# A change to a kernel

A Trainium2 kernel in raw Bass for eight cores. Each change is traced through the code before it is run; then its result is given, and at the end why.

## The inputs

From the reference program:

~~~python
D_MODEL = 1024
BATCH = 8
SEQ = 2048
DEPTH = 1
DEC_BATCH = 128
DEC_SEQ = 1
PAST_LEN = 16384
PAGE_SIZE = 128
MIX_WIDTH = D_MODEL
POOL_WINDOWS = (2, 4, 8, 16)
POOL_GROUPS = len(POOL_WINDOWS)
POOL_WIDTH = MIX_WIDTH // 2
POOL_GC = POOL_WIDTH // POOL_GROUPS
POOL_HIST = max(POOL_WINDOWS) - 1
CONV_WIDTH = MIX_WIDTH - POOL_WIDTH
CONV_HEADS = 8
CONV_K = 3
IN_COLS = POOL_WIDTH + 3 * CONV_WIDTH
D_FF = 2816
PLE_DIM = 256
EPS = 1e-6
kernel_name = "hybrid_pool_shortconv_convffn_step"
def setup_inputs(seed: int = 0) -> dict:
    key = jax.random.key(seed)
    ks = iter(jax.random.split(key, 32))
    f32 = jnp.float32
    nrm = lambda shape, s=1.0: (jax.random.normal(next(ks), shape, f32) * s)
    gain = lambda shape: 1.0 + 0.05 * jax.random.normal(next(ks), shape, f32)
    return {
        "x_prompt": nrm((BATCH, SEQ, D_MODEL)),
        "x_sample": nrm((DEC_BATCH, DEC_SEQ, D_MODEL)),
        "state_pool": nrm((DEPTH, DEC_BATCH, POOL_HIST, POOL_WIDTH)),
        "state_conv": nrm((DEPTH, DEC_BATCH, CONV_K - 1, CONV_WIDTH)),
        "state_ffn": nrm((DEPTH, DEC_BATCH, CONV_K - 1, 2 * D_FF)),
        "p_prompt": nrm((DEPTH, BATCH, SEQ, PLE_DIM)),
        "p_sample": nrm((DEPTH, DEC_BATCH, DEC_SEQ, PLE_DIM)),
        "g_mix": gain((DEPTH, D_MODEL)),
        "w_in": nrm((DEPTH, D_MODEL, IN_COLS), D_MODEL ** -0.5),
        "w_pool": nrm((DEPTH, POOL_GROUPS, POOL_GC, POOL_GC), POOL_GC ** -0.5),
        "pool_scale": gain((DEPTH, POOL_WIDTH)),
        "conv_w": nrm((DEPTH, CONV_K, CONV_WIDTH), CONV_K ** -0.5),
        "conv_b": nrm((DEPTH, CONV_WIDTH), 0.02),
        "w_out": nrm((DEPTH, MIX_WIDTH, D_MODEL), MIX_WIDTH ** -0.5),
        "g_ffn": gain((DEPTH, D_MODEL)),
        "w_up": nrm((DEPTH, D_MODEL, 2 * D_FF), D_MODEL ** -0.5),
        "ffn_conv_w": nrm((DEPTH, CONV_K, 2 * D_FF), CONV_K ** -0.5),
        "ffn_conv_b": nrm((DEPTH, 2 * D_FF), 0.02),
        "w_down": nrm((DEPTH, D_FF, D_MODEL), D_FF ** -0.5),
        "g_ple": gain((DEPTH, D_MODEL)),
        "w_ple_gate": nrm((DEPTH, D_MODEL, D_MODEL), D_MODEL ** -0.5),
        "w_ple_proj": nrm((DEPTH, PLE_DIM, D_MODEL), PLE_DIM ** -0.5),
        "g_final": gain((D_MODEL,)),
    }
~~~

## The kernel

This version passes the check below. Parts that the changes do not touch are left out, as marked.

~~~python
import numpy as np
from contextlib import ExitStack
import concourse.bass as bass
import concourse.mybir as mybir
from concourse.bass_utils import run_bass_kernel_spmd
F32 = mybir.dt.float32
F32R = mybir.dt.float32r
AF = mybir.ActivationFunctionType
ALU = mybir.AluOpType
NCORES = 8
NPROMPT = 2048
NS = 16
BW = 416
BN = (416, 416, 416, 408, 408)
# ... lines 15 to 17 left out
NPR_LAST = BN[LASTB] - NS
# ... lines 19 to 28 left out
NW = 10
WCOL = 1024
NUNIT = 102
NRS = 5
EPS = 1e-6
GM, GF, GP, GFIN, PSC, CW, CB, FW, FB, NV = 0, 8, 16, 24, 32, 36, 48, 52, 184, 228
# ... lines 35 to 43 left out
    def tick(self, *name):
        self.n += 1
        assert name not in self.at, name
        self.at[name] = self.n
        return 1
# ... lines 49 to 52 left out
class Lane:
# ... lines 54 to 56 left out
    def wait_ge(self, sem, count):
        if self.seen.get(sem.name, 0) < count:
            self.seen[sem.name] = count
            self.e.wait_ge(sem, count)
# ... lines 61 to 67 left out
    first = [(q, S) for S in up_subs(t, 0, 0) for q in range(3)] if pi == 0 else []
    rest = [(j, S) for j in range(3 if pi == 0 else j0, j1) for S in up_subs(t, pi, j)]
    return first + rest
def conv_subs(t, j):
    return SINGLES[t] if t == 1 and j == 3 else SUBS[t]
def pair_of(subs, b):
# ... lines 74 to 83 stand in the diff
FILL = {0: (1, 0, 2), 1: (2, 0, 5)}
FILL_LAST = (1, 0, 1)
PROJ_ORDER = (0, 1, 2, 4, 5, 6, 3, 7)
X4S = (4, 5, 6, 7)
GSQ = (0, 1, 2, 3, 6, 7, 0, 1)
# ... lines 89 to 100 left out
    return kind in ("ffn", "ple") and b not in (2, LASTB)
# ... lines 102 to 111 left out
class Homes:
    def __init__(self):
        self.bank, self.bank_before = {}, {}
        self.scr, self.scr_before = {}, {}
        self.root, self.root_before = {}, {}
        self.had = {}
        self.next = {"ps": 0, "scr": 0, "rs": 0}
# ... lines 119 to 121 left out
    def take_banks(self, n, *name):
        for i in list(self.cool):
            self.cool[i] -= n
            if self.cool[i] <= 0:
                del self.cool[i]
        p = self.next["ps"]
        for _ in range(16):
            if n == 2 and p % 2:
                p = (p + 1) % 8
            if not any((p + i) in self.held or (p + i) in self.cool for i in range(n)):
                break
            p = (p + 1) % 8
        else:
            raise AssertionError("banks")
        self.next["ps"] = (p + n) % 8
        self.bank[name] = p
        self.bank_before[name] = tuple(self.had.get(("ps", p + i)) for i in range(n))
        for i in range(n):
            self.had["ps", p + i] = name
        return p
    def hold_stat(self, *name):
        for c in (7, 6, 5, 4):
            if c not in self.held:
                self.held.add(c)
                self.bank[("st",) + name] = c
                self.bank_before[("st",) + name] = (self.had.get(("ps", c)),)
# ... lines 148 to 180 left out
    def walk(self):
        self.hold_stat("mix", 0)
        self.rest_stat("mix", 0)
        for t in range(2):
# ... lines 185 to 225 left out
            for bi, b in enumerate(TILES[t]):
# ... lines 227 to 230 left out
    def walk_u_weighed(self):
        for g in range(4):
            self.take_scr("row", (0, 1), g, keep=True)
        for b in TILES[0]:
            if b:
                self.hold_stat("mix", b)
            for g in range(4):
                self.take_banks(1, "u", b, g)
# ... lines 239 to 241 left out
    def walk_u(self, t):
        for bi, b in enumerate(TILES[t]):
            for g in range(4):
                self.take_scr("row", (b,), g, keep=True)
            for g in range(4):
                self.take_banks(1, "u", b, g)
# ... lines 248 to 261 left out
    def walk_conv(self, t):
# ... lines 263 to 279 left out
        for j in range(4):
            for si, S in enumerate(conv_subs(t, j)):
                nf = FILL_LAST if t == 1 and j == 3 else FILL[t]
                self.take_banks(len(S), "cg", j, S)
                self.take_scr("cg", j, S)
                self.take_banks(len(S), "hv", j, S)
# ... lines 286 to 293 stand in the diff
                        self.cool[p + i] = 8
                fill(nf[2])
        for _ in more:
            pass
    def walk_proj(self, t, kind, b):
        blks = TILES[t]
        bi = blks.index(b)
        norm = "ffn" if kind == "po" else "ple"
        if kind == "po" and b == LASTB:
# ... lines 303 to 308 stand in the diff
            if bi and oc == 3:
                self.rest_stat(norm, blks[bi - 1])
# ... lines 311 to 320 stand in the diff
        for oc in range(8):
            self.take_banks(1, "gt", b, oc)
            if bi == 0 and oc == 0 and t == 0:
                self.take_root("mix", 4)
                self.rest_stat("mix", 4)
            self.take_banks(1, "gp", b, oc)
            self.take_scr("gt", b, oc)
# ... lines 328 to 339 left out
def build_pass(found):
    nc = bass.Bass("TRN2", target_bir_lowering=False, dynamic_dma_scratch_size=2048)
    homes = Homes()
    PE, ACT, DVE, POOL = (Tally(found and found[i]) for i in range(4))
    def din(name, shape):
        return nc.dram_tensor(name, shape, F32, kind="ExternalInput").ap()
    def dout(name, shape):
        return nc.dram_tensor(name, shape, F32, kind="ExternalOutput").ap()
    xT = din("xT", [NBLK, 128, 8, BW])
    pT = din("pT", [NBLK, 128, 2, BW]).bitcast(F32R)
    vec_d = din("vec", [128, NV])
    spn_d = din("sp_need", [128, 416])
    sp_d = din("sp_in", [128, 15, 64])
    sc_d = din("sc_in", [128, 2, 64])
# ... lines 354 to 359 stand in the diff
    f_out_d = dout("f_out", [128, 44, 18])
    nps_d = dout("nps", [128, 14, 64])
    ncs_d = dout("ncs", [128, 64])
    nfs_d = dout("nfs", [128, 704])
    unit_cols = [8] * 4 + [8] * 12 + [8] * 8
# ... lines 365 to 367 left out
    assert len(unit_cols) == NUNIT
# ... lines 369 to 375 left out
    with es:
        def sb(name, shape, dt=F32):
            return es.enter_context(nc.sbuf_tensor(name, shape, dt))
# ... lines 379 to 382 left out
        WS = sb("WS", [128, NW, WCOL], F32R)
        RS = sb("RS", [128, NRS, BW])
        WP = sb("WP", [128, 4, 128], F32R)
# ... lines 386 to 394 left out
        INVC = sb("INVC", [128, 4, 16])
        UOUT = sb("UOUT", [128, 4, 31])
        COUT = sb("COUT", [128, 4, 18])
        FOUT = sb("FOUT", [128, 44, 18])
        PS = es.enter_context(nc.psum_tensor("PS", [128, 8, 512], F32))
# ... lines 400 to 407 stand in the diff
        y_out = [sem("y_out%d" % b) for b in range(LASTB)]
        y_last = [sem("y_last%d" % q) for q in range(4)]
        RAW = R[:, RSLOT[3], :, :].rearrange("p k c -> p (k c)")
        U2 = RAW[:, 0:4 * ROWW].rearrange("p (g c) -> p g c", g=4)
        X4 = SCR[:, 4:8, :, :].rearrange("p s b c -> p (s b) c")
        def vcol(c):
            return VEC[:, c:c + 1]
        def r_at(b, k):
            return R[:, RSLOT[b], k, 0:BN[b]]
        def r_wide(S, k):
            return R[:, RSLOT[S[0]]:RSLOT[S[0]] + len(S), k, 0:BN[S[0]]]
        def h_at(b, k, halo=0):
            return H[:, k, HBASE[b] - halo:HBASE[b] + BN[b]]
        def g_at(b, k):
            o = GSLOT[b] * BW
            return GB[:, k, o:o + BN[b]]
        def g_wide(S, k):
            o = GSLOT[S[0]] * BW
            return GB[:, k, o:o + len(S) * BW].rearrange("p (b c) -> p b c", b=len(S))[:, :, 0:BN[S[0]]]
        def scr(i, S, a=0, z=None):
            z = BN[S[0]] if z is None else z
            return SCR[:, i, 0:len(S), 16 + a:16 + z]
        def psv(bank, S, a=0, z=None):
            z = BN[S[0]] if z is None else z
            return PS[:, bank:bank + len(S), a:z]
        def row(S, g, a, z, bi=0, nb=1):
            if S == (2,):
                return U2[:, g:g + 1, 16 + a:16 + z]
            return SCR[:, homes.scr["row", S, g], bi:bi + nb, 16 + a:16 + z]
        def sq_at(kind, b, k):
            if (kind, b) in FOLDED:
                return place_at(kind, b, PLACE[k])
            if kind == "fin":
                o = GSLOT[b] * BW
                return GB[:, GSQ[k], o:o + BN[b]]
            return h_at(b, k)
        def place_at(kind, b, p):
            if (kind, b) == ("mix", 3):
                o = p // 2 * BW
                return GB[:, 6 + p % 2, o:o + BN[b]]
            o = (0 if kind == "mix" else GSLOT[b]) * BW
            return GB[:, GPLACE[p], o:o + BN[b]]
        def norm_in(kind, b, k):
            if (kind, b) == ("mix", 4):
                return X4[:, k, 0:BN[4]]
            return r_at(b, k)
        def root_at(kind, b):
            if (kind, b) in homes.root:
                return RS[:, homes.root[kind, b], 0:BN[b]]
            return PS[:, homes.bank["st", kind, b], 0:BN[b]]
        def stat_at(kind, b):
            return PS[:, homes.bank["st", kind, b], 0:BN[b]]
# ... lines 460 to 469 left out
        def w_at(u, nk):
            return WS[:, u % NW, 0:nk * 128].rearrange("p (k o) -> p k o", k=nk)
        def pe_program(e):
            w = Lane(e)
            ones_taken = {}
            def unit(t, u):
                i = t * NUNIT + u
                w.wait_ge(w_landed[i % NW], 16 * (i // NW + 1))
                return i
            def bank_free(name, i=0):
# ... lines 480 to 486 stand in the diff
                elif old[0] == "st":
                    w.wait_ge(dve_done, DVE("ap", *old[1:], 7))
                else:
                    w.wait_ge(dve_done, DVE(*old))
            def side_by_side(groups, b, nk, rhs, ready, halo=0, order=None, after=None, late=0):
                order = order or tuple(range(nk))
                early, half = groups[:len(groups) - late], nk // 2
                steps = [(i, early) for i in range(half)] + [(i, groups[-late:]) for i in range(half if late else 0)]
                for i, now in steps + [(i, groups) for i in range(half, nk)]:
                    k = order[i]
                    for name, S, u in now:
                        lhs = w_at(u, nk)
                        for bi, c in enumerate(S):
                            if i == 0:
                                bank_free(name, bi)
                            ready(c, k)
                            ins = e.matmul(PS[:, homes.bank[name] + bi, 0:BN[c] + halo], lhs[:, k, :], rhs(c, k),
                                           start=i == 0, stop=i == nk - 1)
                        if i == nk - 1:
                            ins.then_inc(pe_done, PE.tick(*name))
                            PE.also("unit", u)
                    if after and i in after:
                        after[i]()
            def group(name, S, u, nk, rhs, ready, halo=0, mid=None):
                lhs = w_at(u, nk)
                for bi, c in enumerate(S):
                    bank_free(name, bi)
                    for k in range(nk):
                        ready(c, k)
                        ins = e.matmul(PS[:, homes.bank[name] + bi, 0:BN[c] + halo], lhs[:, k, :], rhs(c, k),
                                       start=k == 0, stop=k == nk - 1)
                        if bi == len(S) - 1 and k == nk - 1:
                            ins.then_inc(pe_done, PE.tick(*name))
                            PE.also("unit", u)
                    if bi == 0 and mid:
                        mid()
            def ones(kind, b, n=8):
                todo = terms(kind, b)
                i = ones_taken.get((kind, b), 0)
                for what, m in todo[i:i + n]:
                    if i == 0:
                        bank_free(("st", kind, b))
# ... lines 529 to 542 left out
                    e.matmul(stat_at(kind, b), ONES[:, :], rhs, start=i == 0,
                             stop=i == len(todo) - 1).then_inc(pe_done, PE.tick("one", kind, b, i))
                    i += 1
                    if i == len(todo):
                        PE.also("stat", kind, b)
# ... lines 548 to 550 left out
            def h_ready(kind, halo=None):
                def ready(c, k):
# ... lines 553 to 555 left out
                return ready
# ... lines 557 to 561 left out
            def u_weighed_stage():
                us = [unit(0, 0)]
                for g in range(4):
                    if g:
                        us.append(unit(0, g))
                    group(("u", 0, g), (0,), us[g], 8, g_at, weighed_ready)
                side_by_side([(("u", 1, g), (1,), us[g]) for g in range(4)], 1, 8, g_at, weighed_ready)
                side_by_side([(("u", 2, g), (2,), us[g]) for g in (0, 1)], 2, 8, g_at, weighed_ready,
                             after={3: lambda: ones("mix", 1)})
                side_by_side([(("u", 2, g), (2,), us[g]) for g in (2, 3)], 2, 8, g_at, weighed_ready)
            def u_stage(t):
                ready = h_ready("mix", "hsm")
                for b in TILES[t]:
# ... lines 575 to 588 stand in the diff
                    for si, S in enumerate(conv_subs(t, j)):
                        u = 4 + 3 * j
# ... lines 591 to 598 stand in the diff
                    ones("ffn", b)
                    if t == 1:
                        ones("fin", 2)
                return ready_sums
# ... lines 603 to 622 stand in the diff
                    for q in range(2):
                        u = UP0[pi] + 2 * (j - PARTS[pi][0]) + q
                        first = pi == 0 and n == 0 and q == 0
                        group(("up", q, j, S), S, unit(t, u), 8, h_rhs(2), ready, halo=2,
                              mid=(lambda: ones("ffn", TILES[t][-1])) if first else None)
            def g_ready(t, pi):
                def ready(c, k):
                    j = PARTS[pi][0] + k
                    w.wait_ge(pool_done, POOL("g", j, pair_of(up_subs(t, pi, j), c)))
                return ready
            def down_stage(t, pi):
                ready = g_ready(t, pi)
                nk = PARTS[pi][1] - PARTS[pi][0]
                for gi, ocs in enumerate(down_groups(t)):
                    for S in SUBS[t]:
                        if gi == 0:
                            side_by_side([(("dn", pi, oc, S), S, unit(t, DN0[pi] + oc)) for oc in ocs], S, nk, g_at,
                                         ready, late=(0, 1)[t])
                        else:
                            for oc in ocs:
                                group(("dn", pi, oc, S), S, unit(t, DN0[pi] + oc), nk, g_at, ready)
                    if t == 0 and pi == 1 and gi == 2:
                        ones("mix", 3)
            def last_down_stage(t):
                ready = g_ready(t, 2)
                blks = TILES[t]
                for bi, b in enumerate(blks):
                    side_by_side([(("pd", b, oc), (b,), unit(t, DN0[2] + oc)) for oc in range(4)], b, 8, g_at, ready,
                                 after={3: lambda: ones("ple", blks[bi - 1])} if bi else None)
                    for oc in range(8):
                        if oc >= 4:
                            group(("pd", b, oc), (b,), unit(t, DN0[2] + oc), 8, g_at, ready)
                        if oc > 5 and not chained("ple", b):
                            ones("ple", b, 1)
            def gate_stage(t):
                ready = h_ready("ple")
                blks = TILES[t]
                for bi, b in enumerate(blks):
                    for oc in range(8):
                        u = GT0 + 5 * (oc // 4)
                        group(("gt", b, oc), (b,), unit(t, u + (0, 1, 3, 4)[oc % 4]), 8, h_rhs(0), ready)
# ... lines 664 to 667 left out
                        i = unit(t, u + 2)
                        wp = WS[:, i % NW, 0:1024].rearrange("p (k o) -> p k o", k=2)
                        c0 = (oc % 4) * 128
                        bank_free(("gp", b, oc))
                        w.wait_ge(act_done, ACT("half", b))
                        for k in range(2):
                            ins = e.matmul(PS[:, homes.bank["gp", b, oc], 0:BN[b]], wp[:, k, c0:c0 + 128],
                                           g_at(b, 4 + k), start=k == 0, stop=k == 1)
                        ins.then_inc(pe_done, PE.tick("gp", b, oc))
                        PE.also("unit", i)
# ... lines 678 to 698 left out
        def act_program(e):
            w = Lane(e)
            def scr_free(*name):
# ... lines 702 to 704 left out
                if old[0] in ("row", "sum0", "sum1"):
                    w.wait_ge(dve_done, DVE("sum_end", *old[1:]))
# ... lines 707 to 722 left out
            def square(kind, b, k):
# ... lines 724 to 727 left out
                elif kind == "ffn":
                    w.wait_ge(dve_done, DVE("po", b, k))
# ... lines 730 to 740 left out
                elif k >= 6 and kind == "fin":
                    if b != LASTB and k == 7:
                        w.wait_ge(dve_done, DVE("pair", kind, b, 0))
                    else:
                        w.wait_ge(pe_done, PE("one", kind, b, k - 6))
                e.activation(out=sq_at(kind, b, k), in_=norm_in(kind, b, k),
                             func=AF.Square).then_inc(act_done, ACT.tick("sq", kind, b, k))
            def close(kind, b, func=AF.Ln):
                w.wait_ge(pe_done, PE("stat", kind, b))
                e.activation(out=root_at(kind, b), in_=stat_at(kind, b), func=func, bias=EPSV[:, 0:1],
                             scale=1.0 / 1024.0).then_inc(act_done, ACT.tick("close", kind, b))
# ... lines 752 to 759 left out
            def root(kind, b):
                w.wait_ge(act_done, ACT("close", kind, b))
                e.activation(out=root_at(kind, b), in_=root_at(kind, b), func=AF.Exp,
                             scale=-0.5).then_inc(act_done, ACT.tick("root", kind, b))
# ... lines 764 to 766 left out
            def rows(b, gs):
                S, bi, halo = ((0, 1), b, 0) if b < 2 else ((b,), 0, 0 if b == 2 else 16)
                for g in gs:
                    w.wait_ge(pe_done, PE("u", b, g))
                    if b > 2:
                        scr_free("row", S, g)
                    bk = homes.bank["u", b, g]
                    e.activation(out=row(S, g, -halo, BN[b], bi), in_=PS[:, bk:bk + 1, 0:halo + BN[b]],
                                 func=AF.Copy).then_inc(act_done, ACT.tick("u", b, g))
            def weighed(b, ks):
                w.wait_ge(vec_landed, 16)
                for k in ks:
                    w.wait_ge(x_landed[X_PIECE[b][k]], 16)
                    e.activation(out=g_at(b, k), in_=r_at(b, k), func=AF.Identity,
                                 scale=vcol(GM + k)).then_inc(act_done, ACT.tick("weighed", b, k))
# ... lines 782 to 784 left out
            def close_twice(b):
                w.wait_ge(pe_done, PE("stat", "mix", b))
                e.activation(out=root_at("rows", b), in_=stat_at("mix", b), func=AF.Ln, bias=EPSV[:, 0:1],
                             scale=1.0 / 1024.0).then_inc(act_done, ACT.tick("close", "mix", b))
                w.wait_ge(act_done, ACT("close", "mix", b))
                for name, out in (("mix", stat_at("mix", b)), ("rows", root_at("rows", b))):
                    e.activation(out=out, in_=root_at("rows", b), func=AF.Exp,
                                 scale=-0.5).then_inc(act_done, ACT.tick("root", name, b))
# ... lines 793 to 802 left out
                rows(2, range(4))
                close_twice(2)
            def u_stage(t):
                for b in TILES[t]:
                    rows(b, range(4))
# ... lines 808 to 818 stand in the diff
                        n = BN[S[0]]
                        CG, CV = homes.scr["cg", j, S], homes.scr["cv", j, S]
                        scr_free("cg", j, S)
                        w.wait_ge(pe_done, PE("cg", j, S))
                        e.activation(out=scr(CG, S, -2), in_=psv(homes.bank["cg", j, S], S, 0, n + 2),
                                     func=AF.Copy).then_inc(act_done, ACT.tick("cg", j, S))
                        scr_free("cv", j, S)
                        w.wait_ge(vec_landed, 16)
# ... lines 827 to 834 stand in the diff
                    if bi:
# ... lines 836 to 845 stand in the diff
                for j, S in up_order(t, pi):
                    n = BN[S[0]]
                    for q in range(2):
                        c = j + 22 * q
                        bk, A = homes.bank["up", q, j, S], homes.scr["up", q, j, S]
                        scr_free("up", q, j, S)
                        w.wait_ge(pe_done, PE("up", q, j, S))
                        if LASTB in S:
                            e.activation(out=FOUT[:, c, :], in_=PS[:, bk + S.index(LASTB), NPR_LAST:n + 2],
                                         func=AF.Copy).then_inc(act_done, ACT.tick("fout", c))
                        e.activation(out=scr(A, S), in_=psv(bk, S, 2, n + 2), func=AF.Identity,
                                     scale=vcol(FW + 88 + c),
                                     bias=vcol(FB + c)).then_inc(act_done, ACT.tick("up", q, j, S))
                    A = homes.scr["up", 0, j, S]
                    w.wait_ge(dve_done, DVE("up", 0, j, S))
                    e.activation(out=scr(A, S), in_=scr(A, S), func=AF.Silu).then_inc(act_done, ACT.tick("silu", j, S))
            def half(b):
                v = GB[:, 4:6, GSLOT[b] * BW:GSLOT[b] * BW + BN[b]]
                w.wait_ge(p_landed[b], 16)
                e.activation(out=v, in_=v, func=AF.Copy, scale=0.5).then_inc(act_done, ACT.tick("half", b))
            def last_down_stage(t):
                blks = TILES[t]
                load_ln(0)
                for bi, b in enumerate(blks):
                    if bi:
                        close("ple", blks[bi - 1])
                    for oc in range(8):
# ... lines 873 to 877 left out
                        if bi == len(blks) - 1 and oc == 4:
                            half(blks[0])
            def gate_stage(t):
                blks = TILES[t]
                for bi, b in enumerate(blks):
                    for oc in range(8):
# ... lines 884 to 887 left out
                        scr_free("gt", b, oc)
                        w.wait_ge(pe_done, PE("gt", b, oc))
                        e.activation(out=scr(homes.scr["gt", b, oc], (b,)), in_=psv(homes.bank["gt", b, oc], (b,)),
                                     func=AF.Tanh, scale=0.5).then_inc(act_done, ACT.tick("gt", b, oc))
# ... lines 892 to 895 left out
                        if oc == 6 and b != blks[-1]:
                            half(blks[bi + 1])
                        if bi and oc == 0:
                            square("fin", blks[bi - 1], 7)
                        if bi and t == 0 and oc == 2:
                            close("fin", blks[bi - 1], AF.Identity)
# ... lines 902 to 921 left out
        def dve_program(e):
            w = Lane(e)
            def scr_free(*name):
# ... lines 925 to 927 left out
                if old[0] in ("row", "sum0", "sum1"):
                    w.wait_ge(dve_done, DVE("sum_end", *old[1:]))
# ... lines 930 to 950 left out
            def apply(kind, b, k):
                w.wait_ge(vec_landed, 16)
                w.wait_ge(act_done, ACT("root", kind, b))
                if kind == "mix" and b > 2:
                    w.wait_ge(pe_done, PE("gt", b - 3, 7))
# ... lines 956 to 1009 left out
            def weighed(b, ks):
                w.wait_ge(vec_landed, 16)
# ... lines 1012 to 1045 left out
            def conv_stage(t):
# ... lines 1047 to 1050 left out
                for j in range(4):
                    for S in conv_subs(t, j):
# ... lines 1053 to 1055 left out
                        w.wait_ge(act_done, ACT("cg", j, S))
                        w.wait_ge(pe_done, PE("hv", j, S))
# ... lines 1058 to 1076 left out
                        w.wait_ge(pe_done, PE("bg", j, S))
# ... lines 1078 to 1082 left out
            def add_r(*name):
                kind, b, oc = name
                w.wait_ge(pe_done, PE(*name))
# ... lines 1086 to 1127 left out
            def state_bases():
# ... lines 1129 to 1134 left out
                w.wait_ge(state_landed, 48)
# ... lines 1136 to 1158 left out
            def down_stage(t, pi):
                for gi, ocs in enumerate(down_groups(t)):
                    for S in SUBS[t]:
                        for oc in ocs:
                            w.wait_ge(pe_done, PE("dn", pi, oc, S))
# ... lines 1164 to 1172 left out
            def gate_stage(t):
                blks = TILES[t]
                for bi, b in enumerate(blks):
# ... lines 1176 to 1190 left out
                    for oc in range(8):
                        T = homes.scr["gt", b, oc]
                        w.wait_ge(act_done, ACT("gt", b, oc))
                        w.wait_ge(pe_done, PE("gp", b, oc))
                        e.scalar_tensor_tensor(out=scr(T, (b,)), in0=scr(T, (b,)), scalar=1.0,
                                               in1=psv(homes.bank["gp", b, oc], (b,)), op0=ALU.add,
# ... lines 1197 to 1199 left out
                        if (b, oc) == (LASTB, 7):
                            w.wait_ge(dve_done, DVE("gp", b, oc))
                            e.tensor_tensor(out=r_at(b, oc), in0=SCR[:, T, 0, 16:16 + BN[b]], in1=r_at(b, oc),
# ... lines 1203 to 1214 left out
            for t in range(2):
# ... lines 1216 to 1218 left out
                proj_stage(t, "po", "ffn")
# ... lines 1220 to 1226 left out
        def pool_program(e):
            w = Lane(e)
            sent = [0]
            def weights(n):
                for _ in range(n):
                    i = sent[0]
                    if i == NUNIT * len(TILES):
# ... lines 1234 to 1242 stand in the diff
                    if (p, q) in ADD_SQ:
                        w.wait_ge(act_done, ACT("sq", kind, b, ADD_SQ[p, q]))
                    for before in ADD_AFTER.get((p, q), ()):
                        if kind == "fin" and before in DVE_ADDS:
                            w.wait_ge(dve_done, DVE("pair", kind, b, DVE_ADDS.index(before)))
# ... lines 1248 to 1251 left out
            def conv_stage(t):
# ... lines 1253 to 1255 left out
                def some(n):
                    for _ in range(n):
# ... lines 1258 to 1264 left out
                        if left[g] == 0:
                            S = (LASTB,)
                            w.wait_ge(act_done, ACT("u", LASTB, g))
                            e.tensor_copy(out=UOUT[:, g, :], in_=row(S, g, NPR_LAST - 15, BN[LASTB])[:, 0, :]
                                          ).then_inc(pool_done, POOL.tick("uout", g))
                for j in range(4):
                    for S in conv_subs(t, j):
                        nf = FILL_LAST if t == 1 and j == 3 else FILL[t]
                        some(nf[0])
                        if LASTB in S:
                            o = 16 + NPR_LAST
                            w.wait_ge(dve_done, DVE("hv", j, S))
                            e.tensor_copy(out=COUT[:, j, :],
                                          in_=SCR[:, homes.scr["cg", j, S], S.index(LASTB), o - 2:16 + BN[LASTB]]
# ... lines 1279 to 1281 left out
            def pairs_stage(t, kind):
                blks = TILES[t]
                for bi, b in enumerate(blks):
# ... lines 1285 to 1291 left out
                    for oc in range(8):
# ... lines 1293 to 1303 left out
                        if t == 0 and kind == "ple":
                            fold("mix", 4, *{(1, 5): ((0, 1),),
                                             (2, 3): ((4, 5), (1, 3))}.get((bi, oc), ()))
                        if bi == len(blks) - 1 and oc > 3:
                            weights(1)
                    if kind == "ple":
                        o = GSLOT[b] * BW
                        w.wait_ge(pe_done, PE("pd", b, 7))
                        e.dma_start(out=GB[:, 4:6, o:o + BW], in_=pT[b]).then_inc(p_landed[b], 16)
            def up_stage(t, pi):
                order = up_order(t, pi)
# ... lines 1315 to 1326 left out
            def gate_stage(t):
                blks = TILES[t]
                for bi, b in enumerate(blks):
                    for oc in range(8):
                        if (b, oc) != (LASTB, 7):
                            w.wait_ge(dve_done, DVE("gp", b, oc))
                            e.tensor_tensor(out=r_at(b, oc), in0=SCR[:, homes.scr["gt", b, oc], 0, 16:16 + BN[b]],
                                            in1=r_at(b, oc), op=ALU.add).then_inc(pool_done, POOL.tick("r", b, oc))
                        if t == 0 and bi == 1 and oc == 0:
                            w.wait_ge(pe_done, PE("gt", 0, 7))
# ... lines 1337 to 1358 left out
            e.dma_start(out=VEC[:, :], in_=vec_d).then_inc(vec_landed, 16)
# ... lines 1360 to 1362 left out
            s0 = homes.scr["row", (0, 1), 0]
            assert all(homes.scr["row", (0, 1), g] == s0 + g for g in range(4))
            e.memset(SCR[:, s0:s0 + 4, 0, 0:16], 0.0).then_inc(pool_done, POOL.tick("history", 0))
            for g, wdw in enumerate(POOL_W):
# ... lines 1367 to 1376 left out
            e.dma_start(out=WP[:, :, :], in_=w_pool_d).then_inc(wp_landed, 16)
# ... lines 1378 to 1385 left out
            for t in range(2):
# ... lines 1387 to 1392 left out
                if t == 1:
                    w.wait_ge(pool_done, POOL("hsf_kept"))
                    w.wait_ge(pe_done, PE("bg", 3, (4,)))
# ... lines 1396 to 1398 left out
                for pi in range(3):
                    up_stage(t, pi)
                    if pi < 2:
                        for gi, ocs in enumerate(down_groups(t)):
# ... lines 1403 to 1407 left out
        def sp_program(e):
# ... lines 1409 to 1413 left out
            w.wait_ge(w_landed[0], 16)
# ... lines 1415 to 1419 left out
            for g in range(4):
                w.wait_ge(dve_done, DVE("sum_end", (2,), g))
            e.dma_start(out=RAW[:, 0:416], in_=spn_d).then_inc(state_landed, 16)
            e.dma_start(out=RAW[:, 416:544], in_=sc_d.rearrange("p a b -> p (a b)")).then_inc(state_landed, 16)
            e.dma_start(out=RAW[:, 544:1952], in_=sf_d.rearrange("p a b -> p (a b)")).then_inc(state_landed, 16)
# ... lines 1425 to 1430 stand in the diff
                _, q, j, S = homes.scr_before["x4", s]
                w.wait_ge(pool_done, POOL("g", j, S))
            e.dma_start(out=X4[:, :, 0:BW], in_=xT[4]).then_inc(x_landed[10], 16)
            w.wait_ge(dve_done, DVE("ap", "fin", 0, 7))
            e.dma_start(out=yT[0], in_=R[:, RSLOT[0], :, :]).then_inc(y_out[0], 16)
# ... lines 1436 to 1441 left out
            e.dma_start(out=u_out_d, in_=UOUT[:, :, :]).then_inc(side_out, 16)
            w.wait_ge(pool_done, POOL("cout", 3))
            e.dma_start(out=c_out_d, in_=COUT[:, :, :]).then_inc(side_out, 16)
            w.wait_ge(act_done, ACT("fout", 43))
            e.dma_start(out=f_out_d, in_=FOUT[:, :, :]).then_inc(side_out, 16)
            w.wait_ge(dve_done, DVE("ap", "fin", 3, 7))
            e.dma_start(out=yT[3], in_=R[:, RSLOT[3], :, :]).then_inc(y_out[3], 16)
            for q, (k0, k1) in enumerate(((0, 3), (3, 5), (5, 7), (7, 8))):
# ... lines 1450 to 1452 left out
            w.wait_ge(side_out, 96)
# ... lines 1454 to 1471 left out
    return nc, [c.at for c in (PE, ACT, DVE, POOL)]
def _pack_vec(inp):
    v = np.zeros((128, NV), np.float32)
    v[:, GM:GM + 8] = inp["g_mix"][0].reshape(8, 128).T
    v[:, GF:GF + 8] = inp["g_ffn"][0].reshape(8, 128).T
    v[:, GP:GP + 8] = inp["g_ple"][0].reshape(8, 128).T
    v[:, GFIN:GFIN + 8] = inp["g_final"].reshape(8, 128).T
    v[:, PSC:PSC + 4] = inp["pool_scale"][0].reshape(4, 128).T
    for k in range(3):
        v[:, CW + 4 * k:CW + 4 * k + 4] = inp["conv_w"][0][k].reshape(4, 128).T
        v[:, FW + 44 * k:FW + 44 * k + 44] = inp["ffn_conv_w"][0][k].reshape(44, 128).T
    v[:, CB:CB + 4] = inp["conv_b"][0].reshape(4, 128).T
    v[:, FB:FB + 44] = inp["ffn_conv_b"][0].reshape(44, 128).T
    return v
def _pack_weights(inp):
    out = np.zeros((NUNIT, 128, WCOL), np.float32)
    pos = [0]
    def put(rows, cols):
        nk = rows.shape[0] // 128
        m = rows[:, cols].reshape(nk, 128, -1).transpose(1, 0, 2).reshape(128, -1)
        out[pos[0], :, 0:m.shape[1]] = m
        pos[0] += 1
    def rng(*starts):
        return np.concatenate([np.arange(s, s + 128) for s in starts])
    w_in = inp["w_in"][0]
# ... lines 1497 to 1501 left out
    for oc in range(8):
        put(inp["w_out"][0], rng(128 * oc))
    for (j0, j1) in PARTS:
        for j in range(j0, j1):
            put(inp["w_up"][0], rng(128 * j))
            put(inp["w_up"][0], rng(2816 + 128 * j))
        for oc in range(8):
            put(inp["w_down"][0][128 * j0:128 * j1], rng(128 * oc))
    for q in range(2):
        for oc in (4 * q, 4 * q + 1):
            put(inp["w_ple_gate"][0], rng(128 * oc))
        put(inp["w_ple_proj"][0], np.arange(512 * q, 512 * q + 512))
        for oc in (4 * q + 2, 4 * q + 3):
            put(inp["w_ple_gate"][0], rng(128 * oc))
    assert pos[0] == NUNIT
    return out
def _blocks(a, nk):
    out = np.zeros((NBLK, 128, nk, BW), np.float32)
    for b in range(NBLK):
        out[b, :, :, 0:BN[b]] = a[:, BO[b]:BO[b] + BN[b]].reshape(nk, 128, BN[b]).transpose(1, 0, 2)
    return out
def kernel(**inp):
    inp = {k: np.asarray(v) for k, v in inp.items()}
    f = np.float32
# ... lines 1526 to 1532 stand in the diff
        sl = slice(NS * b, NS * b + NS)
        x = np.concatenate([inp["x_prompt"][b].T, inp["x_sample"][sl, 0].T], axis=1)
        p = np.concatenate([inp["p_prompt"][0, b].T, inp["p_sample"][0, sl, 0].T], axis=1)
        spv = inp["state_pool"][0, sl].reshape(NS, 15, 4, 128).transpose(3, 1, 2, 0)
        scv = inp["state_conv"][0, sl].reshape(NS, 2, 4, 128).transpose(3, 1, 2, 0)
        sfv = inp["state_ffn"][0, sl].reshape(NS, 2, 44, 128).transpose(3, 1, 2, 0)
        need = np.concatenate([spv[:, 15 - POOL_ROWS[g]:15, g, :] for g in range(4)], axis=1)
        m = dict(shared)
        m.update({
            "xT": _blocks(x, 8), "pT": _blocks(p, 2),
            "sp_need": np.ascontiguousarray(need.reshape(128, 416), f),
            "sp_in": np.ascontiguousarray(spv.reshape(128, 15, 64), f),
            "sc_in": np.ascontiguousarray(scv.reshape(128, 2, 64), f),
            "sf_in": np.ascontiguousarray(sfv.reshape(128, 2, 704), f),
# ... lines 1547 to 1551 left out
    y_prompt = np.empty((8, NPROMPT, 1024), f)
    y_sample = np.empty((128, 1, 1024), f)
    npp = np.empty((1, 8, 15, 512), f)
    ncp = np.empty((1, 8, 2, 512), f)
    nfp = np.empty((1, 8, 2, 5632), f)
    nps = np.empty((1, 128, 15, 512), f)
    ncs = np.empty((1, 128, 2, 512), f)
    nfs = np.empty((1, 128, 2, 5632), f)
    for b in range(NCORES):
        o = outs[b]
        sl = slice(NS * b, NS * b + NS)
        y = np.concatenate([o["yT"][q][:, :, 0:BN[q]].transpose(1, 0, 2).reshape(1024, BN[q])
# ... lines 1564 to 1577 left out
~~~

## The check

Each version is built for the chip and then run in the instruction-level simulator with its race detector on. The run must end, and the outputs must be finite and agree with the reference within bounds. A version can fail by a data race, a semaphore race, a deadlock, NaN or inf, wrong values, a read of memory that it has not written, or a refusal by the build. The simulator fills memory that was never written with NaN and refuses most reads of bytes that still belong to an earlier tile.

## Change 1, to the kernel above

~~~diff
--- before.py
+++ after.py
@@ -74,10 +74,6 @@
     return next(S for S in subs if b in S)
 def down_groups(t):
     return ((0, 1), (2, 3), (4, 5), (6, 7)) if t == 0 else ((0, 1, 2), (3, 4), (5, 6), (7,))
-PROJ_AT = ({(1, 0): (((0, 1), 0),), (1, 1): (((0, 1), 1),), (2, 0): (((2,), 0),), (2, 1): (((2,), 1),),
-            (3, 0): (((0, 1), 2),), (3, 1): (((0, 1), 3),)},
-           {(0, 0): (((3,), 0), ((3,), 1)), (1, 0): (((3,), 2),), (2, 0): (((3,), 3),)})
-PROJ_LEFT = ((((2,), 2), ((2,), 3)), tuple(((4,), g) for g in range(4)))
 SUMS_FIRST = (((0, 1), 0),)
 SUMS = ((((0, 1), 1), ((2,), 0), ((0, 1), 2), ((2,), 1), ((0, 1), 3), ((2,), 2), ((2,), 3)),
         tuple(((4,), g) for g in range(4)))
@@ -286,8 +282,9 @@
                 fill(nf[0])
                 self.take_scr("cv", j, S)
                 fill(nf[1])
-                for S_, g in PROJ_AT[t].get((j, si), ()):
-                    self.take_banks(len(S_), "pm", S_, g)
+                if t == 0 and (j, si) == (3, 0):
+                    for g in range(4):
+                        self.take_banks(1, "wm", 0, g)
                 p = self.take_banks(len(S), "bg", j, S)
                 if j == 3 and S[0] > 2:
                     for i in range(len(S)):
@@ -303,6 +300,9 @@
             self.hold_stat("fin", 2)
         for oc in range(4):
             self.take_banks(1, kind, b, oc)
+        if kind == "po" and b == 0:
+            for g in range(4):
+                self.take_banks(1, "wm", 1, g)
         for oc in range(8):
             if oc >= 4:
                 self.take_banks(1, kind, b, oc)
@@ -311,10 +311,6 @@
                 if kind == "po" and b == LASTB:
                     self.take_root("fin", 2)
                     self.rest_stat("fin", 2)
-            if not bi and kind == "po":
-                for i, (S, g) in enumerate(PROJ_LEFT[t]):
-                    if 8 - len(PROJ_LEFT[t]) + i - 1 == oc:
-                        self.take_banks(len(S), "pm", S, g)
     def walk_gate(self, t, bi, b):
         if b != 2:
             self.hold_stat("fin", b)
@@ -354,6 +350,7 @@
     sf_d = din("sf_in", [128, 2, 704])
     wst_d = din("wst", [NUNIT, 128, WCOL]).bitcast(F32R)
     w_pool_d = din("w_pool", [128, 4, 128]).bitcast(F32R)
+    wm_d = nc.dram_tensor("wm", [8, 128, WCOL], F32).ap().bitcast(F32R)
     yT = dout("yT", [NBLK, 128, 8, BW])
     u_out_d = dout("u_out", [128, 4, 31])
     c_out_d = dout("c_out", [128, 4, 18])
@@ -400,8 +397,8 @@
         def sem(name):
             return es.enter_context(nc.semaphore(name))
         pe_done, act_done, dve_done, pool_done = (sem(n + "_done") for n in ("pe", "act", "dve", "pool"))
-        vec_landed, wp_landed, state_landed, side_out = (
-            sem(n) for n in ("vec_landed", "wp_landed", "state_landed", "side_out"))
+        vec_landed, wp_landed, state_landed, side_out, wm_stored = (
+            sem(n) for n in ("vec_landed", "wp_landed", "state_landed", "side_out", "wm_stored"))
         x_landed = [sem("x_landed%d" % i) for i in range(12)]
         p_landed = [sem("p_landed%d" % b) for b in range(NBLK)]
         w_landed = [sem("w_landed%d" % i) for i in range(NW)]
@@ -480,7 +477,7 @@
                 old = homes.bank_before[name][i]
                 if old is None:
                     return
-                if old[0] in ("u", "cg", "pm", "gt"):
+                if old[0] in ("u", "cg", "wm", "gt"):
                     w.wait_ge(act_done, ACT(*old))
                 elif old[0] == "st" and old[1:] in homes.root:
                     w.wait_ge(act_done, ACT("close", *old[1:]))
@@ -575,14 +572,13 @@
                     for gs in ((0, 1), (2, 3)):
                         us = [unit(t, g) for g in gs]
                         side_by_side([(("u", b, g), (b,), u) for g, u in zip(gs, us)], b, 8, h_rhs(16), ready, halo=16)
-            def pool_projection(S, g):
-                name = ("pm", S, g)
-                w.wait_ge(wp_landed, 16)
-                for bi, c in enumerate(S):
-                    bank_free(name, bi)
-                    w.wait_ge(dve_done, DVE("sum_end", S, g))
-                    ins = e.matmul(PS[:, homes.bank[name] + bi, 0:BN[c]], WP[:, g, :], g_at(c, g), start=True, stop=True)
-                ins.then_inc(pe_done, PE.tick(*name))
+            def merged(half):
+                slot = [unit(0, 16 + 4 * half + q) for q in range(4)][0] % NW
+                for g in range(4):
+                    bank_free(("wm", half, g))
+                    w.wait_ge(act_done, ACT("wp", g))
+                    e.matmul(PS[:, homes.bank["wm", half, g], :], WP[:, g, :], WS[:, slot:slot + 4, g * 128:(g + 1) * 128],
+                             start=True, stop=True).then_inc(pe_done, PE.tick("wm", half, g))
             def conv_stage(t):
                 ready = h_ready("mix", ("halo", None)[t])
                 for j in range(4):
@@ -591,8 +587,8 @@
                         group(("cg", j, S), S, unit(t, u), 8, h_rhs(2), ready, halo=2,
                               mid=(lambda: ones("mix", 2)) if (j, S) == (0, (0, 1)) else None)
                         group(("hv", j, S), S, unit(t, u + 1), 8, h_rhs(2), ready, halo=2)
-                        for S_, g in PROJ_AT[t].get((j, si), ()):
-                            pool_projection(S_, g)
+                        if t == 0 and (j, si) == (3, 0):
+                            merged(0)
                         group(("bg", j, S), S, unit(t, u + 2), 8, h_rhs(0), ready)
             def closing(t, b):
                 def ready_sums():
@@ -603,20 +599,23 @@
             def out_stage(t):
                 def ready(c, k):
                     if k < 4:
-                        w.wait_ge(act_done, ACT("pm", (0, 1) if c < 2 else (c,), k))
+                        w.wait_ge(dve_done, DVE("sum_end", (0, 1) if c < 2 else (c,), k))
                     else:
                         w.wait_ge(dve_done, DVE("bg", k - 4, pair_of(conv_subs(t, k - 4), c)))
+                def out_unit(oc):
+                    if t == 0:
+                        w.wait_ge(act_done, ACT("wm", oc // 4, 3))
+                    return unit(t, 16 + oc)
                 blks = TILES[t]
                 for bi, b in enumerate(blks):
-                    side_by_side([(("po", b, oc), (b,), unit(t, 16 + oc)) for oc in range(4)], b, 8, g_at, ready,
-                                 order=PROJ_ORDER, after={3: closing(t, blks[bi - 1])} if bi else None)
+                    after = {3: closing(t, blks[bi - 1])} if bi else {4: lambda: merged(1)} if t == 0 else None
+                    side_by_side([(("po", b, oc), (b,), out_unit(oc)) for oc in range(4)], b, 8, g_at, ready,
+                                 order=PROJ_ORDER, after=after)
                     for oc in range(8):
                         if oc >= 4:
-                            group(("po", b, oc), (b,), unit(t, 16 + oc), 8, g_at, ready)
+                            group(("po", b, oc), (b,), out_unit(oc), 8, g_at, ready)
                         if oc > 5 and not chained("ffn", b):
                             ones("ffn", b, 1)
-                        if not bi and oc - 7 + len(PROJ_LEFT[t]) in range(len(PROJ_LEFT[t])):
-                            pool_projection(*PROJ_LEFT[t][oc - 7 + len(PROJ_LEFT[t])])
             def up_stage(t, pi):
                 ready = h_ready("ffn", (None, "hsf")[t])
                 for n, (j, S) in enumerate(up_order(t, pi)):
@@ -808,11 +807,19 @@
                     if b == 3:
                         close_copied("fin", 0)
                         close_copied("fin", 1)
-            def pool_projection(S, g):
-                w.wait_ge(pe_done, PE("pm", S, g))
+            def scaled():
+                w.wait_ge(wp_landed, 16)
                 w.wait_ge(vec_landed, 16)
-                e.activation(out=g_wide(S, g), in_=psv(homes.bank["pm", S, g], S), func=AF.Identity,
-                             scale=vcol(PSC + g)).then_inc(act_done, ACT.tick("pm", S, g))
+                for g in range(4):
+                    e.activation(out=WP[:, g, :], in_=WP[:, g, :], func=AF.Identity,
+                                 scale=vcol(PSC + g)).then_inc(act_done, ACT.tick("wp", g))
+            def merged(half):
+                slot = (16 + 4 * half) % NW
+                for g in range(4):
+                    w.wait_ge(pe_done, PE("wm", half, g))
+                    e.activation(out=WS[:, slot:slot + 4, g * 128:(g + 1) * 128],
+                                 in_=PS[:, homes.bank["wm", half, g], :].rearrange("p (q o) -> p q o", q=4),
+                                 func=AF.Copy).then_inc(act_done, ACT.tick("wm", half, g))
             def conv_stage(t):
                 for j in range(4):
                     for si, S in enumerate(conv_subs(t, j)):
@@ -827,8 +834,10 @@
                         w.wait_ge(dve_done, DVE("hv", j, S))
                         e.activation(out=scr(CV, S), in_=scr(CG, S), func=AF.Identity, scale=vcol(CW + 8 + j),
                                      bias=vcol(CB + j)).then_inc(act_done, ACT.tick("cv", j, S))
-                        for S_, g in PROJ_AT[t].get((j, si), ()):
-                            pool_projection(S_, g)
+                        if t == 0 and (j, si) == (0, 0):
+                            scaled()
+                        if t == 0 and (j, si) == (3, 0):
+                            merged(0)
             def out_stage(t):
                 blks = TILES[t]
                 for bi, b in enumerate(blks):
@@ -836,10 +845,10 @@
                         close("ffn", blks[bi - 1])
                     if b == LASTB:
                         close("fin", 2)
+                    if b == 0:
+                        merged(1)
                     for oc in range(8):
                         square("ffn", b, oc)
-                        if not bi and oc - 7 + len(PROJ_LEFT[t]) in range(len(PROJ_LEFT[t])):
-                            pool_projection(*PROJ_LEFT[t][oc - 7 + len(PROJ_LEFT[t])])
             def up_stage(t, pi):
                 if pi == 0:
                     close("ffn", TILES[t][-1])
@@ -1234,9 +1243,15 @@
                         return
                     if i >= NW:
                         w.wait_ge(pe_done, PE("unit", i - NW))
+                    if i - NW in range(16, 24):
+                        w.wait_ge(wm_stored, 128)
                     u, slot = i % NUNIT, i % NW
                     cols = unit_cols[u] * 128
-                    e.dma_start(out=WS[:, slot, 0:cols], in_=wst_d[u, :, 0:cols]).then_inc(w_landed[slot], 16)
+                    src = wst_d[u, :, 0:cols]
+                    if i >= NUNIT and u in range(16, 24):
+                        w.wait_ge(wm_stored, 128)
+                        src = wm_d[u - 16]
+                    e.dma_start(out=WS[:, slot, 0:cols], in_=src).then_inc(w_landed[slot], 16)
                     sent[0] += 1
             def fold(kind, b, *adds):
                 for p, q in adds:
@@ -1425,6 +1440,9 @@
             e.dma_start(out=nfs_d, in_=sf_d[:, 1, :]).then_inc(side_out, 16)
             e.dma_start(out=ncs_d, in_=sc_d[:, 1, :]).then_inc(side_out, 16)
             e.dma_start(out=nps_d, in_=sp_d[:, 1:15, :]).then_inc(side_out, 16)
+            for oc in range(8):
+                w.wait_ge(act_done, ACT("wm", oc // 4, 3))
+                e.dma_start(out=wm_d[oc], in_=WS[:, (16 + oc) % NW, :]).then_inc(wm_stored, 16)
             w.wait_ge(dve_done, DVE("pools", 3))
             x_in(3, 11)
             for s in X4S:
@@ -1526,7 +1544,7 @@
     shared = {
         "vec": _pack_vec(inp),
         "wst": _pack_weights(inp),
-        "w_pool": np.ascontiguousarray(inp["w_pool"][0].transpose(1, 0, 2), f),
+        "w_pool": np.ascontiguousarray(inp["w_pool"][0].transpose(2, 0, 1), f),
     }
     in_maps = []
     for b in range(NCORES):
~~~

### Trace

1. Hunks in order.
- `PROJ_AT`, `PROJ_LEFT` removed.
- `walk_conv`: the `pm` banks give way to four one-bank takes `("wm", 0, g)` at t = 0, (j, si) = (3, 0), before `bg`.
- `walk_proj`: for `po`, b = 0, four takes `("wm", 1, g)` after the first four `po` takes. The `PROJ_LEFT` takes go.
- New DRAM tensor `wm_d`, [8, 128, 1024], and new semaphore `wm_stored`.
- `bank_free`: `wm` replaces `pm`.
- PE: `merged(half)` replaces `pool_projection`. It is called in `conv_stage` before the (3, 0) `bg`, and in `out_stage` after step 4 of block 0.
- `out_stage`: `ready` waits on `sum_end`; `out_unit` waits on ACT `wm`.
- ACT: `scaled()` writes WP, `merged(half)` writes WS in place.
- Pool `weights`: two new waits on `wm_stored` at 128, and `wm_d` as source in the second pass.
- SP: eight stores WS to `wm_d`.
- Host: `w_pool` transposed (2, 0, 1).

2. Is the algebra right? The old path formed scale·(Wpᵀ·s) and multiplied it by w_out rows. Now `transpose(2, 0, 1)` puts output channel on partitions and input channel on columns. The ACT scale `vcol(PSC + g)` is per partition, so per output channel. `e.matmul(PS[...], WP[:, g, :], WS[:, slot:slot + 4, g * 128:(g + 1) * 128]` gives (input channel) × (4 units × 128), which is Wp·diag(scale)·w_out for row group g. ACT writes it back to the same columns. Values agree.

3. Slots: half 0 gives 16 % 10 = 6, slots 6..9. Half 1 gives 20 % 10 = 0, slots 0..3. Neither wraps. The output is 4·128 = 512 fp32, exactly one bank, and the moving operand is 512 wide. Legal.

4. Could ACT's in-place write race with PE reads of WS? Matmul g reads columns g only, ACT waits `PE("wm", half, g)`, and matmul g+1 reads other columns. The `po` reads come after `w.wait_ge(act_done, ACT("wm", oc // 4, 3))`. SP's stores wait on the same tick, and `w_landed` precedes it through PE. Ordered.

5. Reuse of slots: units 26..33 satisfy `i - NW in range(16, 24)` and wait for 8·16 = 128, the full total of `wm_stored`, so no partial count can meet it. The Trainium skill's DMA page says only the full increment means the data has landed; this wait takes the full sum. In the second pass units 118..125 read `wm_d` behind the same wait.

6. Removed waits: `ACT("pm", ...)` covered reads of the projected rows. The sums now stay in `g_at(c, k)`, and `ready` waits `DVE("sum_end", ...)`, the wait the old projection used before reading those bytes. Covered.

7. WP: `scaled()` waits `wp_landed`, and `merged` waits `ACT("wp", g)`. Closed. The ACT queue at (3, 0) runs `cg`, `cv`, then `merged(0)`.

8. Banks for `merged(0)`: the walk takes cg, hv, wm ×4, bg, which matches PE order. If a wm bank held `hv` of (3, (0, 1)), the wait is `DVE("hv", 3, (0, 1))`, whose inputs (ACT cg, PE hv) are issued before `merged(0)`. If it held an earlier wm, ACT frees it on its own after that matmul. No cycle.

9. Banks for `merged(1)`: PE calls it through `after = ... {4: lambda: merged(1)}` within the `side_by_side` of `po` 0..3, block 0. With late = 0 and nk = 8, steps i = 0..3 run, then 4..7. After i = 4 all four `po` groups are open. Their ticks come only at `if i == nk - 1`, i = 7, which is later in the PE queue than `merged(1)`. So are four banks available besides the four open ones?

10. `take_banks` rotates over 8 banks and skips `self.held`. The walk takes `po` 0..3, then `wm` 1, 0..3, with no other take between: 8 consecutive single banks. With nothing held they fit exactly. With one bank held only 7 rotate, so the eighth take returns to the bank of the first, `("po", 0, 0)`.

11. Is a bank held then? `hold_stat` takes from 7, 6, 5, 4. `walk_proj` is printed up to its takes and contains no hold for (`ffn`, b), yet it does `self.rest_stat(norm, blks[bi - 1])` at oc = 3 of the next block. So the caller holds (`ffn`, 0) before that rest; the caller's lines are left out. For block 2, which is not `chained`, `ones("ffn", b, 1)` runs within its own block at oc > 5, so its bank must be held by that block's own walk. The printed `mix` holds, and the `fin` hold in `walk_gate`, come at the start of their own block. Holding `ffn` 0 ahead of its `po` takes is therefore the likely reading, though its line is unseen.

12. With that hold, take the case by hand with bank 7 held and p = 0: po in 0..3, wm in 4, 5, 6, then 7 is skipped and `("wm", 1, 3)` lands in 0. Any start p gives the same wrap. `bank_before` is `("po", 0, 0)`. In `bank_free` this is neither ACT-freed nor `st`, so it falls to `w.wait_ge(dve_done, DVE(*old))`, DVE `po` 0 0.

13. DVE's `add_r` waits `w.wait_ge(pe_done, PE(*name))` for `po` 0 0. That tick sits on the i = 7 matmul, behind `merged(1)` in PE's own stream. PE waits for DVE and DVE for PE. More held statistics banks only make the wrap earlier. `i == 0` takes of `po` do not help, because nothing releases an open group.

14. Remaining: `i >= NUNIT` selection is right, and `bank_free` on later blocks finds wm freed by ACT. SP's new waits come ahead of `x_in(3, 11)`, whose data is needed after `merged(1)` by the second tile. These add nothing earlier.

15. Weighing: data, slots and stores hold up. The certain-looking fault is the 4 + 4 banks beside a held statistics bank, leaving PE waiting on its own unfinished group. It rests on an unprinted hold placed before block 0's `po` takes, which the surrounding code makes likely. If that hold came later, the version would pass. The forecast is a deadlock in block 0 of the output projection.

Verdict before the run: it deadlocks (chance of passing: 27 in 100).

### Result

The version was refused by the build.

~~~text
ValueError: only gpsimd can initiate dmas that cast (dtypes that differ, or float32r to float32r), but attempted to cast in_=AP(tensor=SBTensorHandle(name='WS', shape=VecI64([128, 10, 1024]), dtype=dt.float32r, base_partition=0, manual_sbuf_range=None, manual_base_name=None, donated_from=None), offset=6144, ap=[[10240, 128], [1, 1024]], const_val=None, runtime_checks=(), dep_tracking_offset=None) to out=AP(tensor=DRamTensorHandle(name='wm', shape=VecI64([8, 128, 1024]), dtype=dt.float32r, base_partition=0, manual_sbuf_range=None, manual_base_name=None, donated_from=None), offset=0, ap=[[1024, 128], [1, 1024]], const_val=None, runtime_checks=(), dep_tracking_offset=None)
  line 334, in build_program: found = build_pass(None)[1]
  line 1487, in build_pass: @block.sync
  line 1489, in _: sp_program(e)
  line 1445, in sp_program: e.dma_start(out=wm_d[oc], in_=WS[:, (16 + oc) % NW, :]).then_inc(wm_stored, 16)
~~~

## Trying a fix

The message refuses `e.dma_start(out=wm_d[oc], in_=WS[:, (16 + oc) % NW, :])` in `sp_program`. Both sides are float32r, `WS` by allocation and `wm_d` by its `.bitcast(F32R)`, and only gpsimd may start a float32r DMA. Offset 6144 is slot 6, so this is oc = 0. The change's new SP store set it off. A repair that leaves the stores on SP needs a plain byte copy. Float32 views of both sides supply it, since ACT has already written the float32r values; moving the stores to Pool would add waits to its weight stream. The new load of `wm_d` is on Pool and may stay. Steps 9 to 13 also name a likely hang, resting on a left-out hold: `("wm", 1, 3)` can reuse the open bank of `("po", 0, 0)`. Taking and running half 1 before those groups removes that too.

~~~diff
--- before.py
+++ after.py
@@ -299,9 +299,9 @@
         if kind == "po" and b == LASTB:
             self.hold_stat("fin", 2)
-        for oc in range(4):
-            self.take_banks(1, kind, b, oc)
         if kind == "po" and b == 0:
             for g in range(4):
                 self.take_banks(1, "wm", 1, g)
+        for oc in range(4):
+            self.take_banks(1, kind, b, oc)
         for oc in range(8):
             if oc >= 4:
@@ -609,5 +609,7 @@
                 blks = TILES[t]
                 for bi, b in enumerate(blks):
-                    after = {3: closing(t, blks[bi - 1])} if bi else {4: lambda: merged(1)} if t == 0 else None
+                    if t == 0 and not bi:
+                        merged(1)
+                    after = {3: closing(t, blks[bi - 1])} if bi else None
                     side_by_side([(("po", b, oc), (b,), out_unit(oc)) for oc in range(4)], b, 8, g_at, ready,
                                  order=PROJ_ORDER, after=after)
@@ -1443,5 +1445,5 @@
             for oc in range(8):
                 w.wait_ge(act_done, ACT("wm", oc // 4, 3))
-                e.dma_start(out=wm_d[oc], in_=WS[:, (16 + oc) % NW, :]).then_inc(wm_stored, 16)
+                e.dma_start(out=wm_d[oc].bitcast(F32), in_=WS[:, (16 + oc) % NW, :].bitcast(F32)).then_inc(wm_stored, 16)
             w.wait_ge(dve_done, DVE("pools", 3))
             x_in(3, 11)
~~~

Both sides of the store become float32, so it no longer casts. With half 1 first, a wrapped `po` bank waits only for ACT's `wm` copy, whose matmul is already ahead in PE's queue. No PE tick lay between the old and new call, so units 20 to 23 need nothing new to arrive. The risks are left-out Pool or bank orderings, and a fault in the second-pass reload that the build refusal hid; a pass is more likely than not. Chance of passing: 72 in 100.

The patched version passed the check.

The run confirms that the patched version builds and passes the simulator; it was not run on a chip. The float32 views cure the refusal. The two hunks that move half 1 rest on step 11's guess at a left-out hold, and no run tested them alone, so neither the hang nor its cure is proven. They give up running the first steps of block 0's `po` groups before `merged(1)`. The message would also allow the stores on Pool, which was not tried.

## Why change 1 failed

The deciding rule is the build's own, in the message: a DMA from float32r to float32r counts as a cast, and only gpsimd may start one. The Trainium skill's DMA page gives the reason: the source is read as float32, so a float32r destination always casts. Before change 1 no printed line stored `WS` to DRAM, and its loads in `weights` were issued by Pool, which the rule permits.

On a chip. The build refuses this version, so no program exists and nothing reaches a chip.

The trace in hindsight. Step 1 listed "eight stores WS to `wm_d`", step 4 checked only their order, and step 15 declared that "stores hold up". No step compared the two dtypes with the issuing queue. Step 15 also said that with a later hold "the version would pass"; that is false, since the build refuses the store wherever the hold lies, and for the same reason the verdict of a deadlock was wrong. The printed `WS` declaration, `.bitcast(F32R)` on `wm_d` and the store's place beside SP's other DMAs were enough, with the DMA page's cast row, to forecast a refusal. The build reports this before any run, so it ranks above a deadlock.

The deadlock of steps 9 to 13 was never run. Its arithmetic is sound if a bank is held, but step 15 leaned on a hold whose line is unprinted. The patched version changes the order of half 1 together with the store, so its pass neither proves that suspicion nor clears it.

To carry over. When a change adds a DMA that touches a float32r buffer, check both operand dtypes against the issuing queue: a float32r destination counts as a cast even from a float32r source, and only gpsimd may issue it.
